# A change to a kernel

A Trainium2 kernel in raw Bass for eight cores. Each change is traced through the code before it is run; then its result is given, and at the end why.

## The inputs

From the reference program:

~~~python
D_MODEL = 1024
BATCH = 8
SEQ = 2048
DEPTH = 2
DEC_BATCH = 128
DEC_SEQ = 4
N_AB = (DEPTH + 1) // 2
N_C = DEPTH // 2
CHUNK = 64
EPS = 1e-6
D_FF = 2816
HGRN_HEADS = 4
HGRN_HEAD_DIM = 128
HGRN_WIDTH = HGRN_HEADS * HGRN_HEAD_DIM
SSM_HEADS = 8
SSM_HEAD_DIM = 64
SSM_INNER = SSM_HEADS * SSM_HEAD_DIM
SSM_GROUPS = 2
SSM_STATE = 128
CONV_W = 4
CONV_DIM = SSM_INNER + 2 * SSM_GROUPS * SSM_STATE
AB_PROJ = 4 * HGRN_WIDTH + SSM_INNER + CONV_DIM + SSM_HEADS
AB_SPLITS = (HGRN_WIDTH, 2 * HGRN_WIDTH, 3 * HGRN_WIDTH, 4 * HGRN_WIDTH,
             4 * HGRN_WIDTH + SSM_INNER, 4 * HGRN_WIDTH + SSM_INNER + CONV_DIM)
AB_WIDTH = HGRN_WIDTH + SSM_INNER
GLA_HEADS = 4
GLA_HEAD_K = 128
GLA_HEAD_V = 256
GLA_KEY = GLA_HEADS * GLA_HEAD_K
GLA_VAL = GLA_HEADS * GLA_HEAD_V
GK_RANK = 16
GK_NORMALIZER = 16.0
GLA_PROJ = 2 * GLA_KEY + 2 * GLA_VAL + GK_RANK
GLA_SPLITS = (GLA_KEY, 2 * GLA_KEY, 2 * GLA_KEY + GLA_VAL, 2 * GLA_KEY + 2 * GLA_VAL)
def setup_inputs(seed: int = 0) -> dict:
    key = jax.random.key(seed)
    keys = list(jax.random.split(key, 29))
    def normal(i, shape, scale):
        return jax.random.normal(keys[i], shape, jnp.float32) * scale
    def gain(i, shape):
        return 1.0 + normal(i, shape, 0.02)
    dt0 = jnp.exp(jax.random.uniform(keys[20], (N_AB, SSM_HEADS), jnp.float32,
                                     minval=math.log(1e-3), maxval=math.log(1e-1)))
    return {
        "x_prompt": normal(0, (BATCH, SEQ, D_MODEL), 1.0),
        "x_sample": normal(1, (DEC_BATCH, DEC_SEQ, D_MODEL), 1.0),
        "state_hgrn": normal(2, (N_AB, DEC_BATCH, HGRN_HEADS, HGRN_HEAD_DIM, HGRN_HEAD_DIM), 0.5),
        "state_ssm": normal(3, (N_AB, DEC_BATCH, SSM_HEADS, SSM_HEAD_DIM, SSM_STATE), 0.5),
        "state_conv": normal(4, (N_AB, DEC_BATCH, CONV_W - 1, CONV_DIM), 1.0),
        "state_gla": normal(5, (N_C, DEC_BATCH, GLA_HEADS, GLA_HEAD_K, GLA_HEAD_V), 1.0),
        "norm_ffn1": gain(6, (DEPTH, D_MODEL)),
        "norm_mix": gain(7, (DEPTH, D_MODEL)),
        "norm_ffn2": gain(8, (DEPTH, D_MODEL)),
        "norm_final": gain(9, (D_MODEL,)),
        "ffn1_w_in": normal(10, (DEPTH, D_MODEL, 2 * D_FF), D_MODEL ** -0.5),
        "ffn1_w_out": normal(11, (DEPTH, D_FF, D_MODEL), D_FF ** -0.5),
        "ffn2_w_in": normal(12, (DEPTH, D_MODEL, 2 * D_FF), D_MODEL ** -0.5),
        "ffn2_w_out": normal(13, (DEPTH, D_FF, D_MODEL), D_FF ** -0.5),
        "ab_w_in": normal(14, (N_AB, D_MODEL, AB_PROJ), D_MODEL ** -0.5),
        "ab_w_out": normal(15, (N_AB, AB_WIDTH, D_MODEL), AB_WIDTH ** -0.5),
        "hgrn_lb_logits": normal(16, (N_AB + 1, HGRN_WIDTH), 0.1),
        "hgrn_norm": gain(17, (N_AB, HGRN_HEAD_DIM)),
        "ssm_conv_w": normal(18, (N_AB, CONV_W, CONV_DIM), CONV_W ** -0.5),
        "ssm_conv_b": normal(19, (N_AB, CONV_DIM), 0.02),
        "ssm_dt_bias": dt0 + jnp.log(-jnp.expm1(-dt0)),
        "ssm_a_log": jnp.log(jax.random.uniform(keys[21], (N_AB, SSM_HEADS), jnp.float32, minval=1.0, maxval=16.0)),
        "ssm_d": gain(22, (N_AB, SSM_HEADS)),
        "ssm_norm": gain(23, (N_AB, SSM_INNER)),
        "gla_w_in": normal(24, (N_C, D_MODEL, GLA_PROJ), D_MODEL ** -0.5),
        "gla_w_gk": normal(25, (N_C, GK_RANK, GLA_KEY), GK_RANK ** -0.5),
        "gla_b_gk": normal(26, (N_C, GLA_KEY), 0.1),
        "gla_norm": gain(27, (N_C, GLA_HEAD_V)),
        "gla_w_out": normal(28, (N_C, GLA_VAL, D_MODEL), GLA_VAL ** -0.5),
    }
~~~

## The kernel

This version passes the check below. Parts that the changes do not touch are left out, as marked.

~~~python
import contextlib
import math
import numpy as np
import ml_dtypes
import concourse.bass as bass
import concourse.mybir as mybir
from concourse.bass_utils import run_bass_kernel_spmd
F32 = mybir.dt.float32
BF16 = mybir.dt.bfloat16
AF = mybir.ActivationFunctionType
ALU = mybir.AluOpType
N_CORES = 8
# ... lines 13 to 26 left out
    def n(self, it, name):
        return it * len(self.names) + self.names.index(name) + 1
    def at(self, it, name):
        self.count += 1
        assert self.count == self.n(it, name), (self.count, it, name)
        return self.s
class Banks:
    def __init__(self, *banks):
        self.banks, self.k, self.last, self.of = banks, 0, {}, {}
    def take(self, e, key, steps, it, name):
        b = self.banks[self.k % len(self.banks)]
        self.k += 1
        if b in self.last:
            e.wait_ge(self.last[b][0].s, self.last[b][1])
        self.last[b] = (steps, steps.n(it, name))
        self.of[key] = b
        return b
# ... lines 44 to 61 left out
CVO = [4, 5, 6, 7, 0, 1, 2, 3]
# ... lines 63 to 74 left out
def build_program():
# ... lines 76 to 131 left out
    with contextlib.ExitStack() as st:
        def sb(name, shape, dt=F32):
# ... lines 134 to 136 left out
        def steps(name, names):
            return Steps(sem(name), names)
# ... lines 139 to 163 left out
        TAIL = sb("tail_sb", [128, 8, 4])
        PS = [st.enter_context(nc.psum_tensor("ps%d" % i, [128, 512], F32)) for i in range(8)]
        PB = [p[:].bitcast(BF16) for p in PS]
        aTf = aT[:].rearrange("p a b -> p (a b)").bitcast(F32)
# ... lines 168 to 190 left out
        CONVX = aTf[:, 0:2048].rearrange("p (c n) -> p c n", c=4)
# ... lines 192 to 198 left out
        BT = Wob[:, 0:1024].rearrange("p (g n) -> p g n", g=2)
        CT = Wob[:, 1024:2048].rearrange("p (g n) -> p g n", g=2)
# ... lines 201 to 206 left out
        DM4 = [aTf[:, 7936:8448], aTf[:, 8448:8960]]
        SNAT = [aTf[:, 8960 + 512 * i:9472 + 512 * i].rearrange("p (a n) -> p a n", a=4) for i in range(2)]
        SNEWf = SST.rearrange("p h v -> p (h v)")
        SNEW = [SNEWf[:, 512 * i:512 * i + 512].rearrange("p (a n) -> p a n", a=4) for i in range(2)]
        ETR = aTf[:, 9984:10496]
        DECP = aTf[:, 10496:10560].rearrange("p (a s) -> p a s", a=4)
# ... lines 213 to 218 left out
        CWh, CBh = cols3[:, 13:45].rearrange("p (c k) -> p c k", k=4), cols3[:, 45:53]
        SNW5, DTBc, ACOL, LNH, ZC = cols3[:, 53:57], cols3[0:8, 57:58], cols3[0:8, 58:59], cols3[:, 59:60], cols3[:, 60:61]
        SSH, RSH, NEGH = tiny[:, 0:4], tiny[:, 4:8], tiny[:, 8:12]
        SSB, RSB = [tiny[:, 12 + 2 * i:14 + 2 * i] for i in range(2)], [tiny[:, 16 + 2 * i:18 + 2 * i] for i in range(2)]
        NXS, NXR = [tiny[:, 20 + i:21 + i] for i in range(2)], [tiny[:, 22 + i:23 + i] for i in range(2)]
# ... lines 224 to 230 stand in the diff
        MSp = aTf[:, 8968:9480]
        WM = [Xb[:, 27552 + 1024 * i:28576 + 1024 * i] for i in range(4)] + [aTb[:, 18960 + 1024 * i:19984 + 1024 * i] for i in range(4)]
        XTK = [Xf[:, 2048 * i:2048 * i + 2048].rearrange("p (t f) -> p t f", t=4) for i in range(2)]
        ZSp = Xf[:, 4096:6144].rearrange("p (t f) -> p t f", t=4)
        CUMB = [Xf[:, c:c + 1024].rearrange("p (h i) -> p h i", h=8) for c in (6144, 16384)]
# ... lines 236 to 238 left out
        MM, BTK, YNp, MSBp = Xb[:, 22528:23552], Xb[:, 23552:23808], Xb[:, 23808:24320], Xb[:, 24320:24832]
# ... lines 240 to 249 left out
        SBC = [Wob[:, 8704 + 512 * i:9216 + 512 * i].rearrange("p (h v) -> p h v", h=4) for i in range(2)]
        XDp, XEp, ONp = Wob[:, 9728:10240], Wob[:, 10240:10752], Wob[:, 10752:11264]
        WS = [sg[c // 4][:, (c % 4) * 128:(c % 4) * 128 + 128] for c in range(7)]
# ... lines 253 to 278 left out
        su_d, su_a = steps("su_d", "lb oml bgk ar tail ct0 ct1 o2 no2 ob hw cw cb sw ac lh zc gw ls nh"), steps("su_a", "sig ar ac")
        nm_a, nm_d, nm_p = steps("nm_a", "sq rt"), steps("nm_d", "rc hn"), steps("nm_p", "t")
        nm_e, nm_f = steps("nm_e", "c"), steps("nm_f", "c")
        EV = {0: (nm_e, 0), 2: (nm_e, 17 - 16), 5: (nm_e, 18 - 16), 1: (nm_f, 0), 3: (nm_f, 17), 4: (nm_f, 34)}
        NM = {0: 0, 1: 17, 2: 34 - 16, 3: 35, 4: 52, 5: 69 - 16}
        ff_g, ff_u, ff_o = steps("ff_g", "m"), steps("ff_u", "m"), steps("ff_o", "m")
        ff_s, ff_m = steps("ff_s", "silu"), steps("ff_m", "mul")
        xu = steps("xu", "m")
        op_p = steps("op_p", "m")
        fin_a, fin_d = steps("fin_a", "sq rt"), steps("fin_d", "rc y")
        hfP, hfA, hfD, lnA = steps("hfP", "f"), steps("hfA", "t"), steps("hfD", "k"), steps("lnA", "l")
        hqP, hqA, hqD = steps("hqP", "q va vb"), steps("hqA", "q va ga vb gb"), steps("hqD", "q ga gb")
        hgD, hgA = steps("hgD", "sc qd ki de"), steps("hgA", "eg en")
        hcP, hcA = steps("hcP", "kt sc oi u0 u1 o"), steps("hcA", "kt b0 b1 b2 b3 b4 b5 b6 b7")
# ... lines 293 to 303 stand in the diff
        ring, bk3, bk4, bk5, bk6, bk7 = Banks(0, 1, 2), Banks(3), Banks(4), Banks(5), Banks(6), Banks(7)
        gzP, gzA, gzL = steps("gzP", "z"), steps("gzA", "e"), steps("gzL", "l")
        gqP, gqA, gqD = steps("gqP", "q k"), steps("gqA", "eg en"), steps("gqD", "sc qd ki de")
        gvP, gvA, gvD = steps("gvP", "v0 v1 v2 v3"), steps("gvA", "v0 g0 v1 g1 v2 g2 v3 g3"), steps("gvD", "g0 g1 g2 g3")
        gcP, gcA = steps("gcP", "kt sc oi ua0 ua1 ub0 ub1 o"), steps("gcA", "kt b0 b1 b2 b3 b4 b5 b6 b7")
        gcD = steps("gcD", "sm w0 w1 w2 w3 w4 w5 w6 w7")
        goA, goG, goD = steps("goA", "s0 s1"), steps("goG", "ms pw"), steps("goD", "rd on0 on1 on2 on3")
        goP, goE, gxD = steps("goP", "t"), steps("goE", "a0 a1"), steps("gxD", "s")
        gring, gb3, gb4, gb5, gb6, gb7 = Banks(0, 1, 2), Banks(3), Banks(4), Banks(5), Banks(6), Banks(7)
        hsP, hsD, hsA = steps("hsP", HS_P), steps("hsD", HS_D), steps("hsA", HS_A)
        gsP, gsD, gsA = steps("gsP", GS_P), steps("gsD", GS_D), steps("gsA", GS_A)
        gkP, gkA = steps("gkP", "k"), steps("gkA", "k")
        bsP, bsD, bsA = steps("bsP", MBS_P), steps("bsD", MBS_D), steps("bsA", MBS_A)
        msP, msD, msA = steps("msP", MTS_P), steps("msD", MTS_D), steps("msA", MTS_A)
        ini_d, ini_g = steps("ini_d", "sst sbf ms msb"), steps("ini_g", "wc")
        fs_p, fs_a = steps("fs_p", "t"), steps("fs_a", "t")
# ... lines 320 to 414 left out
        def _(e):
# ... lines 416 to 424 left out
            for dst, src in ((DTB, dt_bias), (AROW, a_log), (DROW, ssm_d)):
                e.dma_start(out=dst, in_=src[0].partition_broadcast(128)).then_inc(ld_sp, 16)
            e.dma_start(out=SNW, in_=ssm_norm[0].rearrange("(c p) -> p c", p=128)).then_inc(ld_sp, 16)
            e.dma_start(out=DTBc, in_=dt_bias[0].unsqueeze(1)).then_inc(ld_sp, 16)
            e.dma_start(out=ACOL, in_=a_log[0].unsqueeze(1)).then_inc(ld_sp, 16)
            for tt in range(16):
                e.wait_ge(xu.s, XU["m0"] - 34 + 2 * tt + 2)
                e.dma_start(out=xscr[tt * 128:(tt + 1) * 128, :], in_=X[:, tt, :]).then_inc(st_xs, 16)
            e.wait_ge(xu.s, XU["m0"])
            e.dma_start(out=xscr[2048:2112, :], in_=X[0:64, 16, :]).then_inc(st_xs, 16)
            e.wait_ge(st_xs, 16 * 17)
            for t in range(AB_T):
# ... lines 437 to 440 left out
                if 0 <= b < 16:
                    if b % 4 == 0:
                        e.wait_ge(st_cu, 16 * (b // 4 + 1))
                    if b >= 2:
                        e.wait_ge(tbD.s, tbD.n(b - 2, "m1"))
                        e.wait_ge(tbG.s, tbG.n(b - 2, "xe"))
                    e.dma_start(out=CUMB[b % 2], in_=cscr[b // 4][:, b % 4 * 128:b % 4 * 128 + 128].partition_broadcast(128)).then_inc(ld_cu[b % 2], 16)
# ... lines 448 to 452 left out
                    e.dma_start(out=XR[o % 2], in_=xscr[o * 128:(o + 1) * 128, :]).then_inc(ld_xr[o % 2], 16)
                o = t - 6
                if 0 <= o < 16:
# ... lines 456 to 462 stand in the diff
                e.dma_start(out=hgp[h], in_=WC[:, h, :]).then_inc(st_out, 16)
            e.wait_ge(fs_a.s, fs_a.n(0, "t"))
            e.dma_start(out=ssp.rearrange("(a b) p n -> (b p) a n", b=2), in_=Y.rearrange("p (a n) -> p a n", a=4)).then_inc(st_out, 16)
# ... lines 466 to 496 left out
            for tt in range(16):
                e.wait_ge(xu.s, XU["m1"] - 34 + 2 * tt + 2)
# ... lines 499 to 539 left out
        def _(e):
# ... lines 541 to 564 left out
            def pool_ho(i):
# ... lines 566 to 572 left out
                e.tensor_tensor(out=g, in0=g, in1=RSH.unsqueeze(2).to_broadcast([128, 4, 128]), op=ALU.mult).then_inc(hoG.at(i, "gr"), 1)
            def pool_y(b):
                e.wait_ge(tbD.s, tbD.n(b, "y2"))
                e.wait_ge(tbG.s, tbG.n(b, "y3"))
# ... lines 577 to 586 left out
            def pool_x(b):
                e.wait_ge(tbD.s, tbD.n(b, "xd"))
# ... lines 589 to 591 left out
                e.tensor_tensor(out=h8(XEp), in0=h8(XDp), in1=bc8(CUMB[b % 2][:, :, 127], 128), op=ALU.mult).then_inc(tbG.at(b, "xe"), 1)
                x = XTK[b // 4 % 2][:, b % 4, :]
                e.tensor_tensor(out=h8(x), in0=h8(x), in1=bc8(DROW, 128), op=ALU.mult).then_inc(tbG.at(b, "y3"), 1)
            def pool_sub(b):
                e.wait_ge(ld_cu[b % 2], 16 * (b // 2 + 1))
                e.wait_ge(dtA.s, dtA.n(b // 4, "tk"))
                e.tensor_tensor(out=CUMB[b % 2], in0=CUMB[b % 2], in1=TOK[b // 4 % 2][:, 1, b % 4, :].unsqueeze(2).to_broadcast([128, 8, 128]), op=ALU.subtract).then_inc(tbG.at(b, "sb"), 1)
# ... lines 599 to 614 left out
            e.wait_ge(su_d.s, su_d.n(0, "nh"))
# ... lines 616 to 786 left out
        def pe_ab(e):
# ... lines 788 to 792 left out
            def forget(i):
                if i % 4 == 0:
                    ev_wait(e, 1, i + 3)
                b = ring.take(e, ("f", i), hfA, i, "t")
                fm(("f", i), b, i // 4).then_inc(hfP.at(i, "f"), 1)
            def query(i):
                b = ring.take(e, ("q", i), hqD, i, "q")
                fm(("q", i), b, i // 4).then_inc(hqP.at(i, "q"), 1)
            def value(i, half):
                b = ring.take(e, ("v", i, half), hqD, i, ("ga", "gb")[half])
                for s in range(2 if half == 0 else 0):
                    w_ready(e, CH[("vg", i, s)])
                for tl in range(2):
                    t0 = i // 4 * 512 + half * 256 + tl * 128
                    for c in range(8):
                        m = e.matmul(PS[b][:, tl * 256:tl * 256 + 256], lhsT=hT[:, c, t0:t0 + 128],
                                     rhs=Wr[CH[("vg", i, c // 4)] % 8][:].rearrange("p c n -> p (c n)")[:, c % 4 * 256:c % 4 * 256 + 256],
# ... lines 810 to 820 stand in the diff
                m.then_inc(xtP.at(q * 4 + c, "t"), 1)
            def z_gate(n):
                w_ready(e, CH[("z", n)])
                b = ring.take(e, ("z", n), zD, n, "s")
# ... lines 825 to 830 left out
            def scores(i):
                e.wait_ge(hgD.s, hgD.n(i, "ki"))
                b = bk3.take(e, ("kt", i), hcA, i, "kt")
# ... lines 834 to 868 left out
            def out_t(i):
                e.wait_ge(hoD.s, hoD.n(i, "on"))
                b = bk3.take(e, ("ho", i), hoE, i, "oa")
                for ti in range(4):
                    m = e.transpose(out=PB[b][:, ti * 128:(ti + 1) * 128], in_=ONp[:, ti * 128:(ti + 1) * 128], identity=ident[:, :])
# ... lines 874 to 880 stand in the diff
                m.then_inc(tbP.at(b, "bt"), 1)
                k = bk7.take(e, ("cb", b), tbD, b, "cm")
                for g in range(2):
# ... lines 884 to 886 left out
            def ssd(b):
                q, c0 = b // 4, b % 4 * 128
                e.wait_ge(tbD.s, tbD.n(b, "m1"))
                k = bk7.take(e, ("yi", b), tbD, b, "y2")
                for h in range(8):
                    m = e.matmul(PS[k][:, h * 64:(h + 1) * 64], lhsT=MM[:, h * 128:(h + 1) * 128], rhs=XDp[:, h * 64:(h + 1) * 64],
# ... lines 893 to 902 left out
                e.wait_ge(tbG.s, tbG.n(b, "xe"))
# ... lines 904 to 995 left out
            e.wait_ge(tbD.s, tbD.n(15, "q"))
# ... lines 997 to 1274 left out
        def act_ev(e, ns, tt, b):
# ... lines 1276 to 1278 left out
            e.activation(out=hT[:, :, tt * 128:tt * 128 + r], in_=PB[b].rearrange("p (c n) -> p c n", c=8)[:, :, 0:r], func=AF.Copy).then_inc(nm_f.at(EV[ns][1] + tt, "c"), 1)
# ... lines 1280 to 1282 left out
        def act_ffn(e, fs):
            for g in range(2):
                for k, (jl, s) in enumerate(FORDER[g]):
                    n = FTILES[s][1]
                    p = (fs * 2 + g) * 55 + k
                    if g == 0 and k == 20:
                        act_gain(e, NS_OF[fs])
                        if fs == 0:
                            e.wait_ge(su_d.s, su_d.n(0, "lb"))
# ... lines 1292 to 1307 left out
        def act_core_s(e, P_, D_, A_, h, V, ldn):
# ... lines 1309 to 1316 left out
            e.activation(out=KEt[0:64, 0, :], in_=PB[4][0:64, 0:128], func=AF.Copy).then_inc(A_.at(h, "kt"), 1)
            e.wait_ge(ld_s0, 16 * ldn)
            for sq in range(16):
                if sq >= 2:
                    e.wait_ge(P_.s, P_.n(h, "i%d" % (sq - 2)))
                e.activation(out=S0C[sq % 2][:, 0:V], in_=S0F[:, sq, 0:V], func=AF.Copy).then_inc(A_.at(h, "c%d" % sq), 1)
            e.wait_ge(P_.s, P_.n(h, "i15"))
            o32 = aTf[:, 3072:4096].rearrange("p (v n) -> p v n", v=2)[:, 0:nvc, 0:n]
            e.activation(out=o32, in_=PS[6][:, 0:V].rearrange("p (v n) -> p v n", v=nvc)[:, :, 0:n], func=AF.Copy).then_inc(A_.at(h, "o"), 1)
# ... lines 1326 to 1332 left out
        def act_hgrn(e, P_, D_, A_, it, n, h):
# ... lines 1334 to 1348 left out
            if n == 64:
                e.activation(out=VT[0:64, 0, 0:128], in_=PS[3][0:64, 0:128], func=AF.Copy).then_inc(A_.at(it, "v"), 1)
            else:
                e.activation(out=VT[:, :, 0:128], in_=PS[3][:, :].rearrange("p (t v) -> p t v", t=4), func=AF.Copy).then_inc(A_.at(it, "v"), 1)
        def act_gla(e, P_, D_, A_, it, n, h):
# ... lines 1354 to 1359 left out
            e.activation(out=KV[:, 0:n], in_=PS[3][:, 0:n], func=AF.Copy).then_inc(A_.at(it, "k"), 1)
# ... lines 1361 to 1364 left out
            if n == 64:
                e.wait_ge(P_.s, P_.n(it, "v"))
                e.activation(out=VT[0:64, 0, :], in_=PS[5][0:64, 0:256], func=AF.Copy).then_inc(A_.at(it, "v"), 1)
            else:
                for half in range(2):
                    e.wait_ge(P_.s, P_.n(it, "v%d" % half))
                    e.activation(out=VT[:, half * 2:half * 2 + 2, :], in_=PS[(5, 0)[half]][:, :].rearrange("p (t v) -> p t v", t=2),
                                 func=AF.Copy).then_inc(A_.at(it, "v%d" % half), 1)
        def act_ab(e):
            def forget(i):
# ... lines 1375 to 1377 left out
                e.activation(out=TF[i % 2], in_=PS[ring.of[("f", i)]][:, :], func=AF.Tanh, scale=0.5).then_inc(hfA.at(i, "t"), 1)
# ... lines 1379 to 1382 left out
            def decays(i):
                e.wait_ge(hgD.s, hgD.n(i, "sc"))
                if i > 0:
                    e.wait_ge(hgD.s, hgD.n(i - 1, "de"))
                e.activation(out=EG, in_=TF[i % 2], func=AF.Exp, bias=LNH).then_inc(hgA.at(i, "eg"), 1)
                e.activation(out=EN, in_=TF[i % 2], func=AF.Exp, scale=-1.0).then_inc(hgA.at(i, "en"), 1)
            def query(i):
# ... lines 1390 to 1392 left out
                e.activation(out=QVp, in_=PS[ring.of[("q", i)]][:, :], func=AF.Tanh, scale=0.5).then_inc(hqA.at(i, "q"), 1)
            def value(i, half):
# ... lines 1395 to 1399 left out
                p = PS[ring.of[("v", i, half)]][:, :].rearrange("p (t v) -> p t v", t=2)
                t = slice(half * 2, half * 2 + 2)
                e.activation(out=Vp[i % 2][:, t, :], in_=p[:, :, 0:128], func=AF.Copy).then_inc(hqA.at(i, ("va", "vb")[half]), 1)
                e.activation(out=GTp[i % 3][:, t, :], in_=p[:, :, 128:256], func=AF.Tanh, scale=0.5).then_inc(hqA.at(i, ("ga", "gb")[half]), 1)
            def channels(n):
                c = CVO[n % 8]
# ... lines 1406 to 1420 stand in the diff
                e.wait_ge(xtP.s, xtP.n(q * 4 + c, "t"))
                if q >= 2:
                    e.wait_ge(teG.s, teG.n(q * 4 - 5, "y4"))
                e.activation(out=XTK[q % 2][:, :, c * 128:(c + 1) * 128], in_=PS[ring.of[("xt", n)]][:, :].rearrange("p (t f) -> p t f", t=4),
                             func=AF.Copy).then_inc(xtA.at(q * 4 + c, "e"), 1)
            def z_gate(n):
# ... lines 1427 to 1430 left out
                e.activation(out=ZSp[:, :, zc * 128:(zc + 1) * 128], in_=PS[ring.of[("z", n)]][:, :].rearrange("p (t f) -> p t f", t=4),
                             func=AF.Tanh, scale=0.5).then_inc(zA.at(n, "t"), 1)
            def keys(i):
# ... lines 1434 to 1436 left out
                e.activation(out=KTp.rearrange("p t k -> p (t k)"), in_=PB[3][:, 0:512], func=AF.Copy).then_inc(hcA.at(i, "kt"), 1)
            def states(i):
# ... lines 1439 to 1441 left out
                for c in range(8):
                    e.wait_ge(hcD.s, hcD.n(i, "w%d" % c))
                    src, dst = (WS[c], SBFp[:, c, :]) if c < 7 else (WC[:, h, :], SBC[q % 2][:, h, :])
                    e.activation(out=dst, in_=src, func=AF.Copy, scale=DECS[:, i, c:c + 1]).then_inc(hcA.at(i, "b%d" % c), 1)
# ... lines 1446 to 1450 left out
            def out_t(i):
# ... lines 1452 to 1455 left out
                e.activation(out=OATH[q % 2][:, h, :], in_=PB[3][:, 0:512], func=AF.Copy, scale=HNW5).then_inc(hoE.at(i, "oa"), 1)
            def b_tokens(b):
                e.wait_ge(tbP.s, tbP.n(b, "bt"))
                if b > 0:
# ... lines 1460 to 1466 stand in the diff
                e.wait_ge(tbP.s, tbP.n(b, "yx"))
                e.activation(out=MSBp, in_=MSp, func=AF.Copy).then_inc(tbA.at(b, "msb"), 1)
            def y_squares(b):
# ... lines 1470 to 1473 left out
            def y_norm(b):
# ... lines 1475 to 1477 left out
                for g in range(2):
                    e.activation(out=YNp[:, g * 256:(g + 1) * 256], in_=Y[:, g * 256:(g + 1) * 256], func=AF.Copy,
# ... lines 1480 to 1487 left out
            def steps_in(q):
# ... lines 1489 to 1491 left out
                e.activation(out=DTF, in_=PS[ring.of[("dt", q)]][0:8, :], func=AF.Exp, bias=DTBc).then_inc(dtA.at(q, "e"), 1)
# ... lines 1493 to 1495 left out
            def steps_t(q):
                e.wait_ge(dtP.s, dtP.n(q, "tr"))
                if q >= 2:
                    e.wait_ge(tbD.s, tbD.n(q * 4 - 5, "y2"))
                p = PS[ring.of[("dr", q)]][:, 0:64].rearrange("p (k t h) -> p k t h", k=2, t=4)
                e.activation(out=TOK[q % 2][:, 0:2], in_=p, func=AF.Copy).then_inc(dtA.at(q, "tk"), 1)
# ... lines 1502 to 1511 left out
            def norm_t(o):
                e.wait_ge(nxP.s, nxP.n(o, "t"))
                e.activation(out=hT[:, :, o * 128:(o + 1) * 128], in_=PB[ring.of[("nx", o)]].rearrange("p (c n) -> p c n", c=8), func=AF.Copy).then_inc(nxE.at(o, "c"), 1)
            e.wait_ge(ff_o.s, ff_o.n(34 * 2 - 1, "m"))
            e.wait_ge(su_d.s, su_d.n(0, "nh"))
# ... lines 1517 to 1587 left out
            e.activation(out=Y, in_=PS[4][:, :], func=AF.Copy).then_inc(fs_a.at(0, "t"), 1)
        def act_gl(e):
            def low(q):
# ... lines 1591 to 1593 left out
                e.activation(out=gKL[q % 2], in_=PS[gring.of[("lo", q)]][0:16, :], func=AF.Copy).then_inc(gkA.at(q, "k"), 1)
            def forget(i):
# ... lines 1596 to 1598 left out
                e.activation(out=gTF[i % 2], in_=PS[gring.of[("z", i)]][:, :], func=AF.Exp, scale=-1.0, bias=cols[:, 16 + i % 4:17 + i % 4]).then_inc(gzA.at(i, "e"), 1)
# ... lines 1600 to 1602 left out
            def decays(i):
                e.wait_ge(gqD.s, gqD.n(i, "sc"))
                if i > 0:
                    e.wait_ge(gqD.s, gqD.n(i - 1, "de"))
                e.activation(out=gEG, in_=gTF[i % 2], func=AF.Exp, scale=-1.0 / 16, bias=LNS).then_inc(gqA.at(i, "eg"), 1)
                e.activation(out=gEN, in_=gTF[i % 2], func=AF.Exp, scale=1.0 / 16).then_inc(gqA.at(i, "en"), 1)
            def value(i, ti):
# ... lines 1610 to 1615 left out
                e.activation(out=gV[i % 2][:, ti, :], in_=p[:, 0:256], func=AF.Copy).then_inc(gvA.at(i, "v%d" % ti), 1)
                e.activation(out=gGT[i % 3][:, ti, :], in_=p[:, 256:512], func=AF.Tanh, scale=0.5).then_inc(gvA.at(i, "g%d" % ti), 1)
            def keys(i):
# ... lines 1619 to 1621 left out
                e.activation(out=gKT.rearrange("p t k -> p (t k)"), in_=PB[3][:, 0:512], func=AF.Copy).then_inc(gcA.at(i, "kt"), 1)
            def states(i, k):
# ... lines 1624 to 1626 left out
                for c in range(4 * k, 4 * k + 4):
                    e.wait_ge(gcD.s, gcD.n(i, "w%d" % c))
                    src, dst = (gWS[c], gSB[:, c, :]) if c < 7 else (gWC[:, h, :], gSC[q % 2][:, h, :])
                    e.activation(out=dst, in_=src, func=AF.Copy, scale=gDE[:, i, c:c + 1]).then_inc(gcA.at(i, "b%d" % c), 1)
# ... lines 1631 to 1700 left out
        def act_mamba_s(e):
            for c in range(8):
# ... lines 1703 to 1711 left out
                dst = CONVX[:, c, 0:64] if c < 4 else BT[:, c - 4, 0:64] if c < 6 else CT[:, c - 6, 0:64]
# ... lines 1713 to 1885 left out
        def dve_core_s(e, P_, D_, A_, h, V, normcol, oc, ldn):
# ... lines 1887 to 1903 left out
            for q4 in range(4):
                if q4 > 0:
                    e.wait_ge(P_.s, P_.n(h, "u%d" % (q4 * 4 - 1)))
                e.tensor_tensor(out=VBLK[:, :, 0:V], in0=VT[0:64, 0:1, 0:V].to_broadcast([64, 4, V]),
                                in1=maskS[0:64, 64 + q4 * 4:64 + q4 * 4 + 4].unsqueeze(2).to_broadcast([64, 4, V]), op=ALU.mult).then_inc(D_.at(h, "w%d" % q4), 1)
# ... lines 1909 to 1941 left out
        def dve_pair(e, P_, D_, A_, it, r, g):
# ... lines 1943 to 1950 left out
            e.wait_ge(D_.s, D_.n(it, "cm"))
# ... lines 1952 to 1954 left out
        def dve_y(e, P_, D_, A_, it, r, ti, yx):
            e.wait_ge(P_.s, P_.n(it, yx))
            e.wait_ge(A_.s, A_.n(it, "ec"))
            e.tensor_tensor(out=h8(A2[0:r]), in0=h8(PS[7][0:r, :]), in1=bc8(ECUM, r), op=ALU.mult).then_inc(D_.at(it, "y1"), 1)
            e.wait_ge(A_.s, A_.n(it, "yi"))
            e.wait_ge(D_.s, D_.n(it, "y1"))
            e.tensor_tensor(out=A2[0:r], in0=A2[0:r], in1=A1[0:r], op=ALU.add).then_inc(D_.at(it, "y2"), 1)
            e.wait_ge(D_.s, D_.n(it, "y2"))
            e.tensor_tensor(out=h8(A1[0:r]), in0=h8(XTOK[0:r]), in1=bc8(DROW, r), op=ALU.mult).then_inc(D_.at(it, "y3"), 1)
            e.wait_ge(D_.s, D_.n(it, "y3"))
# ... lines 1965 to 1981 left out
        def dve_x(e, P_, D_, A_, it, r):
            e.wait_ge(A_.s, A_.n(it, "xt"))
            e.tensor_tensor(out=h8(XDT[0:r]), in0=h8(XTOK[0:r]), in1=bc8(DT, r), op=ALU.mult).then_inc(D_.at(it, "xd"), 1)
            e.wait_ge(D_.s, D_.n(it, "xd"))
            e.wait_ge(A_.s, A_.n(it, "ee"))
            e.tensor_tensor(out=h8(XEND[0:r]), in0=h8(XDT[0:r]), in1=bc8(EEND, r), op=ALU.mult).then_inc(D_.at(it, "xe"), 1)
            e.wait_ge(P_.s, P_.n(it, "cb"))
            m = maskP if r == 128 else maskS
            e.tensor_tensor(out=CBm[0:r, 0:2 * r].rearrange("p (g i) -> p g i", g=2), in0=PS[0][0:r, 0:2 * r].rearrange("p (g i) -> p g i", g=2),
                            in1=m[0:r, 0:r].unsqueeze(1).to_broadcast([r, 2, r]), op=ALU.mult).then_inc(D_.at(it, "cm"), 1)
        def dve_ab(e):
# ... lines 1993 to 1999 left out
            def decays(i):
# ... lines 2001 to 2007 left out
                e.tensor_scalar(out=DECS[:, i, :], in0=EG.rearrange("p (c j) -> p c j", j=64)[:, :, 63], scalar1=2.0, scalar2=None, op0=ALU.mult).then_inc(hgD.at(i, "de"), 1)
            def query(i):
                e.wait_ge(hqA.s, hqA.n(i, "q"))
                e.scalar_tensor_tensor(out=QVp, in0=QVp, scalar=1.0, op0=ALU.add, in1=PS[ring.of[("q", i)]][:, :], op1=ALU.mult).then_inc(hqD.at(i, "q"), 1)
            def gate(i, half):
                e.wait_ge(hqA.s, hqA.n(i, ("ga", "gb")[half]))
# ... lines 2014 to 2040 stand in the diff
                z = ZSp[:, :, zc * 128:(zc + 1) * 128]
                e.scalar_tensor_tensor(out=z, in0=z, scalar=1.0, op0=ALU.add, in1=PS[ring.of[("z", n)]][:, :].rearrange("p (t f) -> p t f", t=4),
                                       op1=ALU.mult).then_inc(zD.at(n, "s"), 1)
            def mask(i):
                e.wait_ge(hcP.s, hcP.n(i, "sc"))
                e.tensor_tensor(out=STm[:].rearrange("p (t i) -> p t i", t=4), in0=PS[4][:, :].rearrange("p (t i) -> p t i", t=4),
                                in1=maskP[:, :].unsqueeze(1).to_broadcast([128, 4, 128]), op=ALU.mult).then_inc(hcD.at(i, "sm"), 1)
            def states(i):
# ... lines 2049 to 2051 left out
                e.wait_ge(hgD.s, hgD.n(i, "de"))
# ... lines 2053 to 2067 left out
            def out(i):
                e.wait_ge(hoG.s, hoG.n(i, "gr"))
                if i > 0:
                    e.wait_ge(hoP.s, hoP.n(i - 1, "t"))
# ... lines 2072 to 2079 stand in the diff
                    e.wait_ge(tbP.s, tbP.n(b - 1, "yi"))
                    e.wait_ge(tbG.s, tbG.n(b - 1, "xe"))
                e.tensor_tensor(out=h8(XDp), in0=h8(XTK[q % 2][:, ti, :]), in1=bc8(TOK[q % 2][:, 0, ti, :], 128), op=ALU.mult).then_inc(tbD.at(b, "xd"), 1)
            def ssd_pair(b):
# ... lines 2084 to 2086 left out
                e.tensor_tensor(out=DEC[b % 2], in0=CUMB[b % 2][:, :, 127], in1=TOK[q % 2][:, 2, ti, :], op=ALU.mult).then_inc(tbD.at(b, "de"), 1)
                e.wait_ge(tbP.s, tbP.n(b, "cb"))
                e.tensor_tensor(out=CBp.rearrange("p (g i) -> p g i", g=2), in0=PS[7][:, 0:256].rearrange("p (g i) -> p g i", g=2),
# ... lines 2090 to 2097 stand in the diff
                e.wait_ge(dtA.s, dtA.n(q, "ec"))
                if b > 0:
                    e.wait_ge(teA.s, teA.n(b - 1, "n1"))
                e.tensor_tensor(out=h8(Y), in0=h8(PS[5][:, :]), in1=bc8(TOK[q % 2][:, 2, ti, :], 128), op=ALU.mult).then_inc(tbD.at(b, "y1"), 1)
                e.wait_ge(tbD.s, tbD.n(b, "y1"))
                e.tensor_tensor(out=Y, in0=Y, in1=PS[7][:, :], op=ALU.add).then_inc(tbD.at(b, "y2"), 1)
                e.wait_ge(tbD.s, tbD.n(b, "de"))
                if b > 0:
                    e.wait_ge(tbA.s, tbA.n(b - 1, "msb"))
                e.tensor_tensor(out=h8(MSp), in0=h8(MSp), in1=bc8(DEC[b % 2], 128), op=ALU.mult).then_inc(tbD.at(b, "p"), 1)
                e.wait_ge(tbP.s, tbP.n(b, "u"))
                e.wait_ge(tbD.s, tbD.n(b, "p"))
                e.tensor_tensor(out=MSp, in0=MSp, in1=PS[4][:, :], op=ALU.add).then_inc(tbD.at(b, "q"), 1)
# ... lines 2111 to 2120 left out
            def project(o):
                e.wait_ge(ld_xr[o % 2], 16 * (o // 2 + 1))
                for dh in range(2):
                    x = XR[o % 2][:, dh * 512:(dh + 1) * 512]
                    e.wait_ge(opP.s, opP.n(o, "ab"[dh]))
                    e.tensor_tensor(out=x, in0=PS[ring.of[("op", o, dh)]][:, :], in1=x, op=ALU.add).then_inc(opD.at(o, "ab"[dh]), 1)
# ... lines 2127 to 2146 left out
            for t in range(AB_T):
                if t < 16:
                    decays(t)
# ... lines 2150 to 2156 stand in the diff
                if 7 <= t < 23:
                    norm(t - 7)
                if t < 16:
# ... lines 2160 to 2170 left out
                if 4 <= t < 20:
                    ssd_in(t - 4)
                if t + 1 < 16:
# ... lines 2174 to 2181 stand in the diff
                if 4 <= t < 20:
                    ssd_out(t - 4)
                if t < 16:
# ... lines 2185 to 2191 left out
        def dve_gl(e):
# ... lines 2193 to 2195 left out
            def decays(i):
# ... lines 2197 to 2200 left out
                e.tensor_tensor(out=gQD[i % 2], in0=PS[gring.of[("q", i)]][:, :], in1=gEG, op=ALU.mult).then_inc(gqD.at(i, "qd"), 1)
                e.wait_ge(gqP.s, gqP.n(i, "k"))
                e.wait_ge(gqA.s, gqA.n(i, "en"))
                e.tensor_tensor(out=gKI[i % 2], in0=PS[gring.of[("k", i)]][:, :], in1=gEN, op=ALU.mult).then_inc(gqD.at(i, "ki"), 1)
                e.tensor_scalar(out=gDE[:, i, :], in0=gEG.rearrange("p (c j) -> p c j", j=64)[:, :, 63], scalar1=128.0 ** 0.5, scalar2=None,
                                op0=ALU.mult).then_inc(gqD.at(i, "de"), 1)
            def gate(i, ti):
                e.wait_ge(gvA.s, gvA.n(i, "g%d" % ti))
                g = gGT[i % 3][:, ti, :]
                e.scalar_tensor_tensor(out=g, in0=g, scalar=1.0, op0=ALU.add, in1=PS[gring.of[("v", i, ti)]][:, 256:512], op1=ALU.mult).then_inc(gvD.at(i, "g%d" % ti), 1)
            def mask(i):
# ... lines 2212 to 2214 left out
                e.tensor_tensor(out=STm[:].rearrange("p (t i) -> p t i", t=4), in0=PS[4][:, :].rearrange("p (t i) -> p t i", t=4),
                                in1=maskP[:, :].unsqueeze(1).to_broadcast([128, 4, 128]), op=ALU.mult).then_inc(gcD.at(i, "sm"), 1)
            def states(i, k):
# ... lines 2218 to 2220 left out
                e.wait_ge(gqD.s, gqD.n(i, "de"))
# ... lines 2222 to 2243 left out
            def project(o):
                e.wait_ge(ld_xr[o % 2], 16 * (8 + o // 2 + 1))
                for dh in range(2):
                    x = XR[o % 2][:, dh * 512:(dh + 1) * 512]
                    e.wait_ge(opP.s, opP.n(16 + o, "ab"[dh]))
                    e.tensor_tensor(out=x, in0=PS[gring.of[("op", o, dh)]][:, :], in1=x, op=ALU.add).then_inc(opD.at(16 + o, "ab"[dh]), 1)
# ... lines 2250 to 2257 left out
            e.memset(aTf[:, 6144:7168], 0.0).then_inc(ini_g.at(0, "wc"), 1)
# ... lines 2259 to 2341 left out
        def _(e):
            dve_ffn(e, 0)
            for cc in range(2):
                e.memset(tiny[:, 30 + cc:31 + cc], 0.0).then_inc(su_d.at(0, "ct%d" % cc), 1)
            e.wait_ge(su_d.s, su_d.n(0, "oml"))
# ... lines 2347 to 2453 left out
~~~

## The check

Each version is built for the chip and then run in the instruction-level simulator with its race detector on. The run must end, and the outputs must be finite and agree with the reference within bounds. A version can fail by a data race, a semaphore race, a deadlock, NaN or inf, wrong values, a read of memory that it has not written, or a refusal by the build. The simulator fills memory that was never written with NaN and refuses most reads of bytes that still belong to an earlier tile.

## Change 1, to the kernel above

~~~diff
--- before.py
+++ after.py
@@ -224,7 +224,7 @@
         TF, KVp = [aTf[:, 512 * i:512 * i + 512] for i in range(2)], [aTf[:, 1024 + 512 * i:1536 + 512 * i] for i in range(2)]
         EG, EN, QVp = aTf[:, 2048:2560], aTf[:, 2560:3072], aTf[:, 3072:3584]
         GTp = [g.rearrange("p (t v) -> p t v", t=4) for g in (aTf[:, 3584:4096], aTf[:, 4096:4608], Xf[:, 15824:16336])]
-        XBp = [aTf[:, 4608 + 516 * i:5124 + 516 * i] for i in range(2)]
+        EDGE = [aTf[:, 4608 + 24 * i:4632 + 24 * i].rearrange("p (c j) -> p c j", j=3) for i in range(3)]
         ACC, TH = [aTf[:, 5640 + 512 * i:6152 + 512 * i] for i in range(2)], aTf[:, 6664:7176]
         SQ, Y, CBp = aTf[:, 7176:7688], aTf[:, 7688:8200], aTf[:, 8200:8456]
         WC = aTf[:, 8456:8968].rearrange("p (h v) -> p h v", h=4)
@@ -293,11 +293,12 @@
         hcD = steps("hcD", "sm w0 w1 w2 w3 w4 w5 w6 w7")
         hoA, hoG, hoD, hoP = steps("hoA", "sq"), steps("hoG", "ms pw gr"), steps("hoD", "rd on"), steps("hoP", "t")
         hoE, hxD = steps("hoE", "oa"), steps("hxD", "s")
-        cvP, cvA, cvD, cvT = steps("cvP", "x"), steps("cvA", "xb a0"), steps("cvD", "tl tu t1 t2 t3 s"), steps("cvT", "th")
+        cvP, cvA, cvD, cvT = steps("cvP", "x"), steps("cvA", "a0"), steps("cvD", "t1 t2 t3 ed tu"), steps("cvT", "th")
+        cvE, cvS = steps("cvE", "a b c d e"), steps("cvS", "s")
         xtP, xtA, zP, zA, zD = steps("xtP", "t"), steps("xtA", "e"), steps("zP", "z"), steps("zA", "t"), steps("zD", "s")
         dtP, dtA, dtD = steps("dtP", "p tr"), steps("dtA", "e ln tk ec"), steps("dtD", "a c0 c1 c2 c3")
         tbP, tbA = steps("tbP", "bt cb yi yx u"), steps("tbA", "bt ex msb")
-        tbD, tbG = steps("tbD", "mn xd de cm m0 m1 y1 y2 p q"), steps("tbG", "sb xe y3")
+        tbD, tbG = steps("tbD", "xd de cm m0 m1 y1 y2 p q"), steps("tbG", "sb xe y3")
         teA, teG, teP, teE = steps("teA", "s0 s1 n0 n1"), steps("teG", "y4 y5 rm rp"), steps("teP", "t"), steps("teE", "oa")
         opP, opD = steps("opP", "a b"), steps("opD", "a b")
         nxA, nxG, nxD, nxP, nxE = steps("nxA", "sq"), steps("nxG", "ms pw"), steps("nxD", "hn"), steps("nxP", "t"), steps("nxE", "c")
@@ -456,7 +457,7 @@
                     e.wait_ge(opD.s, opD.n(o, "b"))
                     e.dma_start(out=xscr[o * 128:(o + 1) * 128, :], in_=XR[o % 2]).then_inc(st_xr[o % 2], 16)
             for c in range(8):
-                e.wait_ge(cvD.s, cvD.n(31, "s"))
+                e.wait_ge(cvS.s, cvS.n(31, "s"))
                 e.dma_start(out=cvp[:, c * 128:(c + 1) * 128].rearrange("j f -> f j"), in_=TAIL[:, c, 0:3]).then_inc(st_out, 16)
             e.wait_ge(hxD.s, hxD.n(3, "s"))
             for h in range(4):
@@ -810,11 +811,11 @@
                                      start=(tl == 0 and c == 0), stop=(tl == 1 and c == 7), skip_group_check=True)
                 m.then_inc(hqP.at(i, ("va", "vb")[half]), 1)
             def channels(n):
-                b = ring.take(e, ("cv", n), cvA, n, "a0")
+                b = ring.take(e, ("cv", n), cvD, n, "tu")
                 fm(("cv", n), b, n // 8).then_inc(cvP.at(n, "x"), 1)
             def x_tokens(n):
                 q, c = n // 8, CVO[n % 8]
-                e.wait_ge(cvD.s, cvD.n(n, "s"))
+                e.wait_ge(cvS.s, cvS.n(n, "s"))
                 b = ring.take(e, ("xt", n), xtA, q * 4 + c, "e")
                 for ti in range(4):
                     m = e.transpose(out=PS[b][:, ti * 128:(ti + 1) * 128], in_=ACC[n % 2][:, ti * 128:(ti + 1) * 128], identity=identF)
@@ -874,7 +875,7 @@
                 m.then_inc(hoP.at(i, "t"), 1)
             def cb(b):
                 q, c0 = b // 4, b % 4 * 128
-                e.wait_ge(cvD.s, cvD.n(q * 8 + 3, "s"))
+                e.wait_ge(cvS.s, cvS.n(q * 8 + 3, "s"))
                 k = ring.take(e, ("bt", b), tbA, b, "bt")
                 for g in range(2):
                     m = e.transpose(out=PB[k][:, g * 128:(g + 1) * 128], in_=BTp[q % 2][:, g, c0:c0 + 128], identity=ident[:, :])
@@ -1406,15 +1407,14 @@
                 p = PS[ring.of[("cv", n)]][:, :]
                 e.wait_ge(cvP.s, cvP.n(n, "x"))
                 if n >= 2:
-                    e.wait_ge(cvD.s, cvD.n(n - 2, "s"))
+                    e.wait_ge(cvS.s, cvS.n(n - 2, "s"))
                     if CVO[(n - 2) % 8] < 4:
                         e.wait_ge(xtP.s, xtP.n((n - 2) // 8 * 4 + CVO[(n - 2) % 8], "t"))
-                e.activation(out=XBp[n % 2][:, 3:515], in_=p, func=AF.Copy).then_inc(cvA.at(n, "xb"), 1)
                 e.activation(out=ACC[n % 2], in_=p, func=AF.Identity, scale=CWh[:, c, 3:4], bias=CBh[:, c:c + 1]).then_inc(cvA.at(n, "a0"), 1)
             def conv_tanh(n):
-                e.wait_ge(cvD.s, cvD.n(n, "t3"))
+                e.wait_ge(cvD.s, cvD.n(n, "ed"))
                 if n > 0:
-                    e.wait_ge(cvD.s, cvD.n(n - 1, "s"))
+                    e.wait_ge(cvS.s, cvS.n(n - 1, "s"))
                 e.activation(out=TH, in_=ACC[n % 2], func=AF.Tanh).then_inc(cvT.at(n, "th"), 1)
             def x_tokens(n):
                 q, c = n // 8, CVO[n % 8]
@@ -1460,7 +1460,7 @@
                     e.wait_ge(tbP.s, tbP.n(b - 1, "u"))
                 e.activation(out=BTK, in_=PB[ring.of[("bt", b)]][:, 0:256], func=AF.Copy).then_inc(tbA.at(b, "bt"), 1)
             def pairs(b):
-                e.wait_ge(tbD.s, tbD.n(b, "mn"))
+                e.wait_ge(tbG.s, tbG.n(b, "sb"))
                 e.activation(out=CUMB[b % 2], in_=CUMB[b % 2], func=AF.Exp).then_inc(tbA.at(b, "ex"), 1)
             def state_b(b):
                 e.wait_ge(tbD.s, tbD.n(b, "q"))
@@ -2014,27 +2014,38 @@
                 p = PS[ring.of[("v", i, half)]][:, :].rearrange("p (t v) -> p t v", t=2)
                 g = GTp[i % 3][:, half * 2:half * 2 + 2, :]
                 e.scalar_tensor_tensor(out=g, in0=g, scalar=1.0, op0=ALU.add, in1=p[:, :, 128:256], op1=ALU.mult).then_inc(hqD.at(i, ("ga", "gb")[half]), 1)
+            def edges(q):
+                if q > 0:
+                    e.wait_ge(cvD.s, cvD.n(q * 8 - 1, "tu"))
+                else:
+                    e.wait_ge(su_d.s, su_d.n(0, "tail"))
+                w = lambda k, n: CWh[:, :, k:k + 1].to_broadcast([128, 8, n])
+                e.tensor_tensor(out=EDGE[0], in0=TAIL[:, :, 0:3], in1=w(0, 3), op=ALU.mult).then_inc(cvE.at(q, "a"), 1)
+                e.tensor_tensor(out=EDGE[1][:, :, 0:2], in0=TAIL[:, :, 1:3], in1=w(1, 2), op=ALU.mult).then_inc(cvE.at(q, "b"), 1)
+                e.tensor_tensor(out=EDGE[2][:, :, 0:1], in0=TAIL[:, :, 2:3], in1=w(2, 1), op=ALU.mult).then_inc(cvE.at(q, "c"), 1)
+                e.wait_ge(cvE.s, cvE.n(q, "b"))
+                e.tensor_tensor(out=EDGE[0][:, :, 0:2], in0=EDGE[0][:, :, 0:2], in1=EDGE[1][:, :, 0:2], op=ALU.add).then_inc(cvE.at(q, "d"), 1)
+                e.wait_ge(cvE.s, cvE.n(q, "d"))
+                e.tensor_tensor(out=EDGE[0][:, :, 0:1], in0=EDGE[0][:, :, 0:1], in1=EDGE[2][:, :, 0:1], op=ALU.add).then_inc(cvE.at(q, "e"), 1)
             def conv(n):
-                c, x = CVO[n % 8], XBp[n % 2]
-                if n >= 8:
-                    e.wait_ge(cvD.s, cvD.n(n - 8, "tu"))
-                e.tensor_copy(out=x[:, 0:3], in_=TAIL[:, c, 0:3]).then_inc(cvD.at(n, "tl"), 1)
-                e.wait_ge(cvA.s, cvA.n(n, "xb"))
-                e.wait_ge(cvD.s, cvD.n(n, "tl"))
-                e.tensor_copy(out=TAIL[:, c, 0:3], in_=x[:, 512:515]).then_inc(cvD.at(n, "tu"), 1)
+                c, p = CVO[n % 8], PS[ring.of[("cv", n)]]
                 e.wait_ge(cvA.s, cvA.n(n, "a0"))
                 for k in range(3):
                     if k > 0:
                         e.wait_ge(cvD.s, cvD.n(n, "t%d" % k))
-                    e.scalar_tensor_tensor(out=ACC[n % 2], in0=x[:, k:k + 512], scalar=CWh[:, c, k:k + 1], op0=ALU.mult, in1=ACC[n % 2],
+                    e.scalar_tensor_tensor(out=ACC[n % 2][:, 3 - k:512], in0=p[:, 0:509 + k], scalar=CWh[:, c, k:k + 1], op0=ALU.mult, in1=ACC[n % 2][:, 3 - k:512],
                                            op1=ALU.add).then_inc(cvD.at(n, "t%d" % (k + 1)), 1)
+                e.wait_ge(cvE.s, cvE.n(n // 8, "e"))
+                e.wait_ge(cvD.s, cvD.n(n, "t3"))
+                e.tensor_tensor(out=ACC[n % 2][:, 0:3], in0=ACC[n % 2][:, 0:3], in1=EDGE[0][:, c, :], op=ALU.add).then_inc(cvD.at(n, "ed"), 1)
+                e.tensor_copy(out=TAIL[:, c, 0:3], in_=p[:, 509:512]).then_inc(cvD.at(n, "tu"), 1)
             def conv_silu(n):
                 q, c = n // 8, CVO[n % 8]
                 e.wait_ge(cvT.s, cvT.n(n, "th"))
                 if c >= 4 and q >= 2:
                     e.wait_ge(tbP.s, tbP.n(q * 4 - 5, "u"))
                 dst = ACC[n % 2] if c < 4 else BTp[q % 2][:, c - 4, :] if c < 6 else CTp[q % 2][:, c - 6, :]
-                e.scalar_tensor_tensor(out=dst, in0=TH, scalar=1.0, op0=ALU.add, in1=ACC[n % 2], op1=ALU.mult).then_inc(cvD.at(n, "s"), 1)
+                e.scalar_tensor_tensor(out=dst, in0=TH, scalar=1.0, op0=ALU.add, in1=ACC[n % 2], op1=ALU.mult).then_inc(cvS.at(n, "s"), 1)
             def z_gate(n):
                 q, zc = divmod(n, 4)
                 e.wait_ge(zA.s, zA.n(n, "t"))
@@ -2072,8 +2083,6 @@
                 e.tensor_tensor(out=ONp, in0=PS[6][:, :], in1=GTp[i % 3].rearrange("p t v -> p (t v)"), op=ALU.mult).then_inc(hoD.at(i, "on"), 1)
             def ssd_in(b):
                 q, ti = divmod(b, 4)
-                e.wait_ge(tbG.s, tbG.n(b, "sb"))
-                e.tensor_scalar(out=CUMB[b % 2], in0=CUMB[b % 2], scalar1=0.0, scalar2=None, op0=ALU.min).then_inc(tbD.at(b, "mn"), 1)
                 e.wait_ge(dtA.s, dtA.n(q, "tk"))
                 e.wait_ge(xtA.s, xtA.n(q * 4 + 3, "e"))
                 if b > 0:
@@ -2090,8 +2099,8 @@
                                 in1=maskF[:, :].unsqueeze(1).to_broadcast([128, 2, 128]), op=ALU.mult).then_inc(tbD.at(b, "cm"), 1)
                 e.wait_ge(tbD.s, tbD.n(b, "cm"))
                 for g in range(2):
-                    e.tensor_tensor(out=MM[:, g * 512:(g + 1) * 512].rearrange("p (h i) -> p h i", h=4), in0=CUMB[b % 2][:, 4 * g:4 * g + 4, :],
-                                           in1=CBp[:, g * 128:(g + 1) * 128].unsqueeze(1).to_broadcast([128, 4, 128]), op=ALU.mult).then_inc(tbD.at(b, "m%d" % g), 1)
+                    e.scalar_tensor_tensor(out=MM[:, g * 512:(g + 1) * 512].rearrange("p (h i) -> p h i", h=4), in0=CUMB[b % 2][:, 4 * g:4 * g + 4, :], scalar=1.0, op0=ALU.min,
+                                           in1=CBp[:, g * 128:(g + 1) * 128].unsqueeze(1).to_broadcast([128, 4, 128]), op1=ALU.mult).then_inc(tbD.at(b, "m%d" % g), 1)
             def ssd_out(b):
                 q, ti = divmod(b, 4)
                 e.wait_ge(tbP.s, tbP.n(b, "yx"))
@@ -2150,7 +2159,10 @@
                 if t + 1 < 16:
                     query(t + 1)
                 if t < 16:
+                    if t % 4 == 0:
+                        edges(t // 4)
                     conv(2 * t)
+                    conv(2 * t + 1)
                 if t + 1 < 16:
                     gate(t + 1, 0)
                     gate(t + 1, 1)
@@ -2174,8 +2186,6 @@
                     scan(t + 1)
                 if 4 <= t < 20:
                     ssd_pair(t - 4)
-                if t < 16:
-                    conv(2 * t + 1)
                 if t % 4 == 0 and 4 <= t <= 16:
                     for zc in range(4):
                         z_gate(t - 4 + zc)
~~~

### Trace

1. The diff in order.
 - `XBp` (two 516-column buffers at `aTf` 4608) becomes three `EDGE` buffers of 24 columns, 4608 to 4680.
 - The step lists change: `cvA` is "a0", `cvD` is "t1 t2 t3 ed tu", `cvE` and `cvS` are new, and `tbD` loses "mn".
 - The SP `TAIL` store, `x_tokens`, `cb`, `channels` and `conv_tanh` wait on `cvS` for the silu.
 - The `("cv", n)` ring bank is released by `cvD` "tu" instead of `cvA` "a0".
 - ACT drops the copy into `XBp`; `conv_tanh` waits for "ed".
 - `pairs` waits for Pool's "sb" directly.
 - DVE gains `edges`; `conv` reads PSUM; the silu increments `cvS`.
 - The clamp of `CUMB` at 0 before Exp becomes a min with 1.0 after it, inside the `MM` product.
 - `conv(2t+1)` moves from after `ssd_pair` to directly after `conv(2t)`.

2. Space and step counts. `EDGE` ends at 4680, inside the old 4608 to 5640, and `ACC` still starts at 5640. In `conv(n)` the increments are t1, t2, t3, "ed", "tu", five per n, so `Steps.at` agrees: n=0 gives 1 to 5, n=31 ends at 160. `cvE` gets a to e per q, 1 to 5 for q=0 and 16 to 20 for q=3. In the old order `cvD` forced the silu of n between `conv(n)` and `conv(n+1)`. The moved conv now precedes the silu of 2t, which is legal only because "s" left `cvD`; `cvS` counts 1 to 32 by itself.

3. Convolution values. With x the chunk and `TAIL[j]` = x[j-3], output t needs w_k·x[t-3+k]. The tensor part writes `ACC[n % 2][:, 3 - k:512]` from `p[:, 0:509 + k]`: k=0 gives columns 3..511 from 0..508, k=2 gives 1..511 from 0..510. Lengths are 509, 510 and 511 on both sides. The missing terms are columns 0..2 for k=0 from `TAIL[0:3]`, 0..1 for k=1 from `TAIL[1:3]`, and 0 for k=2 from `TAIL[2:3]`; `edges` forms exactly these, and "ed" adds all three columns. `TAIL` takes `p[:, 509:512]`, the last three. Channel index c is `CVO[n % 8]` in the taps, the tail and `EDGE[0]`.

4. Are `edges` inputs ready? For q=0 the visible wait is only "tail", while `CWh` carries su_d step "cw", which comes later. Before `edges(0)`, DVE runs `query(1)`, which waits on `hqA` "q" of 1. ACT reaches that increment only after `e.wait_ge(su_d.s, su_d.n(0, "nh"))`, and "nh" is the last su_d step. ACT's wait on `ff_o` also sits ahead of it, so the FFN's use of `aT` is finished. Both reads and writes are ordered.

5. Hazards within `edges` and `conv`. "d" waits for b, so `cvE` is at 2 and both operands exist. "e" waits for d, count 4, which includes c. For q=1, `edges` waits for `cvD` "tu" of 7, count 40, which covers all eight tail updates and every "ed" reader of `EDGE[0]`. `conv` waits for `cvE` "e" before "tu", so `TAIL` is not overwritten while steps a to c read it. The chain t1, t2, t3, "ed" has a wait at each link. "tu" only reads the bank and writes `TAIL`.

6. PSUM. ACT's "a0" read precedes t1 through `cvA`, and DVE is then the bank's only reader until "tu", the bank's new release in `ring.take`. Each tap has one PSUM input plus SBUF `ACC`; the Trainium skill's PSUM page allows one PSUM tensor input per VectorE instruction and fp32 reads at element alignment. No collision remains.

7. `ACC` and `TH` reuse. `channels(n)` waits for `cvS` of n-2; that silu waited on `cvT`, which waited on "ed". For c<4 the `xtP` wait is kept. `conv_tanh(n)` waits for `cvS` of n-1 before overwriting `TH`. `x_tokens` and `cb` wait on the silu that writes their data; q*8+3 covers c = 4 to 7, the B and C channels.

8. Does the SP store of `TAIL` see "tu" of 31? Its own wait is now `cvS` of 31, a different semaphore. "tu" precedes that silu on DVE. Another path exists: the bank of `("cv", 31)` is reused through `ring.take`, whose later takers include `("op", o, dh)`, so PE waits for "tu" of 31. `opP` follows, then `opD` of 15 "b", and SP waits on that for o=15 before reaching the tail stores. The store is ordered.

9. The clamp. `CUMB[p,h,i]` is cum[i] minus cum[p]. Above the useful triangle it can be positive, and Exp may overflow to inf for a head with large A and dt. The product is then min(inf, 1.0) = 1, multiplied by a `CBp` entry that `maskF` has made 0. No inf·0 occurs. Column 127, read unclamped by "de" and "xe", has exponent at most about 0. So `MM` is finite and agrees with the old values. An inf in `CUMB` itself stays there and reaches no output.

10. Removed waits. `ssd_in` no longer waits for "sb", but no longer touches `CUMB`. `pairs` waits for "sb" itself, which carries the DMA load. The wait ahead of "de" is in left-out lines; the old code needed ACT's Exp there as well, so removing "mn" leaves that dependency unaltered.

11. Could the moved `conv(2t+1)` deadlock? It needs "a0" of 2t+1, hence `cvS` of 2t-1, whose silu lies before `conv(2t)` by the old `cvD` order, and the PE product of 2t+1. For t=0 no silu is needed; for t=8 it is n=15; for t=15 it is n=29. If ACT runs `conv_tanh(2t)` first, that needs only "ed" of 2t and `cvS` of 2t-1, both issued earlier. A cycle would arise if PE or ACT placed channel 2t+1 behind something that needs DVE work issued after the moved conv, such as `gate(t+1)`, `ssd_pair` or the silu of 2t. Those two loop orders are left out. The early position does drain both conv banks before the gates, which suits a ring of three banks now released by DVE. Nothing printed closes a cycle.

12. Operands. `scalar_tensor_tensor` with min then mult on [128, 4, 128] views has the same shape as the old product. Broadcasting `CWh[:, :, k:k + 1]` to [128, 8, n] matches `EDGE`'s view. All operands span partitions 0 to 127, so they start in one quadrant.

13. Weighing. Values, reuse and clamping hold on the printed lines. The riskiest new access is the DVE hold on ring banks together with the moved `conv(2t+1)`; the visible closer is the `cvS` wait of n-2, already satisfied by earlier DVE work, with the PE and ACT orders unprinted. The `TAIL` store closes through `opD.n(o, "b")`. The forecast is a pass, with deadlock the main remaining risk.

Verdict before the run: it passes the check (chance of passing: 72 in 100).

### Result

The version produced NaN or inf.

~~~text
NonfiniteError: dt.float32@X_set+6144:[[17408, 128], [1, 1024]]_acted has 307 nonfinite elements, 0.234222412109375%
~~~

## Trying a fix

The message names an fp32 view of `X` at offset 6144, 128 rows of 1024 columns. That is `CUMB[0]`, and its `acted` suffix fits the only printed ACT write there, the Exp in `pairs`. It reports 307 nonfinite elements. `pool_sub` leaves cum[i] minus cum[p] there; for i below p this is positive and can exceed about 88, where fp32 Exp gives inf. The change deleted the "mn" clamp, so Exp sees those values. Step 9 saw the inf but took it as harmless, because `MM` later caps it at 1.0; the check already refuses the Exp result. A repair can bound the exponent at 0 before Exp. Pool can do that after "sb", which keeps the removed pass off DVE. `CUMB[1]` uses the same lines.

~~~diff
--- before.py
+++ after.py
@@ -299,5 +299,5 @@
         dtP, dtA, dtD = steps("dtP", "p tr"), steps("dtA", "e ln tk ec"), steps("dtD", "a c0 c1 c2 c3")
         tbP, tbA = steps("tbP", "bt cb yi yx u"), steps("tbA", "bt ex msb")
-        tbD, tbG = steps("tbD", "xd de cm m0 m1 y1 y2 p q"), steps("tbG", "sb xe y3")
+        tbD, tbG = steps("tbD", "xd de cm m0 m1 y1 y2 p q"), steps("tbG", "sb mn xe y3")
         teA, teG, teP, teE = steps("teA", "s0 s1 n0 n1"), steps("teG", "y4 y5 rm rp"), steps("teP", "t"), steps("teE", "oa")
         opP, opD = steps("opP", "a b"), steps("opD", "a b")
@@ -598,4 +598,6 @@
                 e.wait_ge(dtA.s, dtA.n(b // 4, "tk"))
                 e.tensor_tensor(out=CUMB[b % 2], in0=CUMB[b % 2], in1=TOK[b // 4 % 2][:, 1, b % 4, :].unsqueeze(2).to_broadcast([128, 8, 128]), op=ALU.subtract).then_inc(tbG.at(b, "sb"), 1)
+                e.wait_ge(tbG.s, tbG.n(b, "sb"))
+                e.tensor_scalar(out=CUMB[b % 2], in0=CUMB[b % 2], scalar1=0.0, scalar2=None, op0=ALU.min).then_inc(tbG.at(b, "mn"), 1)
             def pool_go(i):
                 e.wait_ge(goD.s, goD.n(i, "rd"))
@@ -1461,5 +1463,5 @@
                 e.activation(out=BTK, in_=PB[ring.of[("bt", b)]][:, 0:256], func=AF.Copy).then_inc(tbA.at(b, "bt"), 1)
             def pairs(b):
-                e.wait_ge(tbG.s, tbG.n(b, "sb"))
+                e.wait_ge(tbG.s, tbG.n(b, "mn"))
                 e.activation(out=CUMB[b % 2], in_=CUMB[b % 2], func=AF.Exp).then_inc(tbA.at(b, "ex"), 1)
             def state_b(b):
~~~

Every exponent that reaches Exp is now at most 0, so both `CUMB` buffers stay finite, and the kept min with 1.0 changes nothing. `tbG` has four steps per b, in the order sb, mn, xe, y3, and its waits go by name. Pool waits only on its own subtract, so no new cycle arises. The remaining risks are a refused Pool min, and a deadlock or race from the moved `conv` that the NaN hid. Chance of passing: 85 in 100.

The patched version passed the check.

The run confirms that bounding the exponent at 0 before Exp removes the nonfinite values, and that the "mn" count on `tbG` and the moved `conv` pass; the patched version was not run on a chip. The patch cures the fault and keeps the clamp off DVE. It gives up having no separate clamp pass: Pool gains a wait and an instruction per b. The `scalar=1.0, op0=ALU.min` in `MM` is now redundant.

## Why change 1 failed

The deciding rule is in the check: NaN or inf is a failure of its own, listed apart from wrong values, and the run shows it applied to an intermediate. Before the change, the DVE min at 0.0 ahead of Exp kept exp at or below 1.

A chip is probably unharmed by the failing version: min(inf, 1.0) is 1, and the masked `CBp` entry is 0. Column 127, read by "de" and "xe", never has i < p.

The trace in hindsight. Step 9 went wrong. It wrote that "Exp may overflow to inf for a head with large A and dt", then closed with "An inf in `CUMB` itself stays there and reaches no output." It assumed that only outputs are examined.

The step also never sized the exponent. A up to 16 from `ssm_a_log`, 127 steps and dt near 0.1, the upper end of `dt0`, give 16 × 127 × 0.1, about 203, well past the fp32 limit of about 88.7.

Its value argument is sound: exp(min(x, 0)) equals min(exp(x), 1). Step 13 repeated the error by counting "clamping" among what holds, and ranked deadlock as the main risk. The patched version keeps the moved `conv(2t+1)` and the `TAIL` path unchanged, and it passed the simulator.

To carry over. When a clamp moves from before an Exp to after it, size the largest unclamped exponent, masked entries included. Under a check that rejects inf on the way, a later min or zero mask does not excuse the overflow.
